# A change to a kernel

A Trainium2 kernel in Tile. Each change is traced through the code before it is run; then its result is given, and at the end why.

## The inputs

From the reference program:

~~~python
D_MODEL = 1024
BATCH = 1
SEQ = 1024
DEPTH = 1
DEC_BATCH = 8
DEC_SEQ = 1
PAST_LEN = 8192
PAGE_SIZE = 128
MIX_W = D_MODEL
POOL_W = MIX_W // 2
RWKV_W = MIX_W - POOL_W
POOL_WINDOWS = (2, 4, 8, 16)
N_POOL_GROUPS = len(POOL_WINDOWS)
POOL_GC = POOL_W // N_POOL_GROUPS
POOL_BUF = max(POOL_WINDOWS) - 1
HEAD_DIM = 64
N_HEADS = RWKV_W // HEAD_DIM
W_LORA = 64
A_LORA = 64
G_LORA = 128
SHIFT_W = 3 * RWKV_W + W_LORA + A_LORA + G_LORA
IN_W = POOL_W + SHIFT_W
D_FF = 4 * D_MODEL
RMS_EPS = 1e-6
GN_EPS = 64e-5
NORM_EPS = 1e-12
kernel_name = 'hymba_pool_rwkv7_decode_step'
_first_inputs = setup_inputs
_narrow_inputs = setup_inputs
~~~

The reference program's inputs, by name, type and shape:

~~~text
x_prompt: float32 [1, 1024, 1024]
x_sample: float32 [8, 1, 1024]
state_wkv: float32 [1, 8, 8, 64, 64]
state_shift: float32 [1, 8, 1, 1792]
state_pool: float32 [1, 8, 15, 512]
norm1_g: float32 [1, 1024]
w_in: float32 [1, 1024, 2304]
shift_mu: float32 [1, 1792]
pool_w: float32 [1, 4, 128, 128]
pool_scale: float32 [1, 512]
w0: float32 [1, 512]
w_lora_up: float32 [1, 64, 512]
a0: float32 [1, 512]
a_lora_up: float32 [1, 64, 512]
g_lora_up: float32 [1, 128, 512]
k_k: float32 [1, 512]
k_a: float32 [1, 512]
r_k: float32 [1, 8, 64]
ln_x_g: float32 [1, 512]
ln_x_b: float32 [1, 512]
w_out: float32 [1, 1024, 1024]
norm2_g: float32 [1, 1024]
w_up: float32 [1, 1024, 4096]
w_down: float32 [1, 4096, 1024]
norm_f_g: float32 [1024]
~~~

## The kernel

This version passes the check below. Parts that the changes do not touch are left out, as marked.

~~~python
from contextlib import ExitStack
import numpy as np
import concourse.bass as bass
from concourse import mybir
F32 = mybir.dt.float32
F32R = mybir.dt.float32r
AF = mybir.ActivationFunctionType
ALU = mybir.AluOpType
AX = mybir.AxisListType
PSUM = bass.MemoryType.PSUM
DRAM = bass.MemoryType.DRAM
P = 128
D = 1024
NP = 1024
NDEC = 8
T = NP + NDEC
BLK = [(0, 512), (512, 260), (772, 260)]
SEG = [(0, 256), (256, 256), (512, 256), (768, 264)]
HALF = [(0, 512), (512, 520)]
KT = D // P
NJ = 14
BIG = 1.0e38
LEAD = 600
LEADX = 300
LEADS = 1000
LEADW = 0
LEADE = 200
LEADI = 500
LEADJ = 500
NMA = 4
NRKV = 2
NWR = 4
NWH = 6
NX = 2
NXT = 8
NUT = 10
NXO = {"11": 2, "t2": 1, "21": 1, "t3": 1, "t1": 1, "22": 1, "t4": 1}
QUEUE = 1
ORDER = """R0 S0 R1 I0 S1 Q C0 R2 S2 I1 C1 R3 S3 I2 P00 P01 T I3 P02 L R4 C2 S4 C3 R5 S5 I4 R6 C4 S6 I5 R7 C5 S7 I6 C6 P10 I7 P11 P12 D"""
NBV = 3
NSEG = 4
V_G1, V_MU, V_PS, V_A0, V_KK, V_KA, V_RK, V_LG, V_LB, V_G2, V_GF, V_W0 = 0, 8, 22, 26, 30, 34, 38, 42, 46, 50, 58, 66
NVEC = 70
C_ID, C_MS, C_BO, C_CJ, C_ON, C_D = 0, 128, 256, 384, 512, 640
C_RC = C_D + 520
NCONST = C_RC + 64
# ... lines 47 to 62 left out
class Unit:
    def __init__(self, hp, half):
        self.hp, self.half = hp, half
        self.nm = f"{hp}_{half}"
        self.AR, self.RB, self.BKT, self.SV, self.bv = {}, {}, {}, {}, {}
def build(nc, tc, I, O, dbg=None):
    with ExitStack() as ctx:
        _build(ctx, nc, tc, I, O, dbg or {})
def _build(ctx, nc, tc, I, O, dbg):
    V, A, PE, SY, GP = nc.vector, nc.scalar, nc.tensor, nc.sync, nc.gpsimd
    def f32(ap):
        return ap.bitcast(F32)
    def act(out, in_, func=AF.Copy, bias=0.0, scale=1.0, **k):
        A.activation(out, in_, func, bias=bias, scale=scale, **k)
    def open_pool(stack, name, bufs=1, **k):
        return stack.enter_context(tc.tile_pool(name=name, bufs=bufs, **k))
    R = (slice(0, 64), slice(64, 128))
    QM = (A, GP, SY)[QUEUE]
# ... lines 81 to 84 left out
    ps_m = open_pool(ctx, "psm", 2, space=PSUM)
    dr = open_pool(ctx, "scratch", space=DRAM)
    mix_d = [[dr.tile([P, HALF[i][1]], F32, name=f"mix{k}_{i}") for i in range(2)] for k in range(KT)]
    cst = cp.tile([P, NCONST], F32, name="cst")
    vec = cp.tile([P, NVEC], F32, name="vec")
    SY.dma_start(vec, I["vecs"])
    ident = cst[:, C_ID:C_ID + 128]
    MS = cst[:, C_MS:C_MS + 128]
    BO = cst[:, C_BO:C_BO + 128]
    CJ = cst[:, C_CJ:C_CJ + 128]
    ON = cst[:, C_ON:C_ON + 128]
    DM = cst[:, C_D:C_D + 520]
    col = lambda base, i: vec[:, base + i:base + i + 1]
    sm = cp.tile([P, 4], F32, name="sm")
# ... lines 99 to 101 left out
    ona = cp.tile([P, 26], F32, name="ona")
    omu, oka, na0, nw0 = ona[:, 0:14], ona[:, 14:18], ona[:, 18:22], ona[:, 22:26]
# ... lines 104 to 106 left out
    V.tensor_scalar(na0, vec[:, V_A0:V_A0 + 4], -1.0, None, ALU.mult)
    def rstd(out, ps, ms, tmp):
        act(ms, ps, AF.Identity, bias=EPS6, scale=1.0 / D)
        act(tmp, ms, AF.Ln)
        act(out, tmp, AF.Exp, scale=-0.5)
        V.tensor_tensor(tmp, out, out, op=ALU.mult)
        V.scalar_tensor_tensor(tmp, tmp, -0.5, ms, ALU.mult, ALU.mult)
        V.scalar_tensor_tensor(out, tmp, 1.5, out, ALU.add, ALU.mult)
    def sigm(out, in_, bias, scale, last_bias=0.0):
        act(out, in_, AF.Exp, bias=bias, scale=scale)
        V.tensor_scalar(out, out, BIG, None, ALU.min)
        act(out, out, AF.Ln, bias=1.0)
        act(out, out, AF.Exp, scale=-1.0, bias=last_bias)
    def weights(src, into=None, q=GP):
        out = []
        n = int(np.prod(src.shape[1:]))
        for o in range(0, n, 512):
            w = min(512, n - o)
            raw = wp.tile([P, 512], F32, tag="wr", name="wr", bufs=NWR)
            if len(src.shape) > 2:
                q.dma_start(raw.rearrange("p (m c) -> p m c", c=P), src)
            else:
                q.dma_start(raw[:, :w], src[:, o:o + w])
            if into:
                h, l = into
            else:
                h = wp.tile([P, 512], F32R, tag="wh", name="wh", bufs=NWH)
                l = wp.tile([P, 512], F32R, tag="wl", name="wl", bufs=NWH)
            with tc.high_priority(offset=LEADW):
                act(h[:, :w], raw[:, :w])
                V.tensor_tensor(l[:, :w], raw[:, :w], f32(h[:, :w]), op=ALU.subtract)
            out += [(h[:, c:c + P], l[:, c:c + P]) for c in range(0, w, P)]
        return out
    def split(raw):
        h = wp.tile([P, 512], F32R, tag="wh", name="wh", bufs=NWH)
        l = wp.tile([P, 512], F32R, tag="wl", name="wl", bufs=NWH)
        act(h, raw)
        V.tensor_tensor(l, raw, f32(h), op=ALU.subtract)
        return h, l
    def gemm(ps, w, ops):
        n = 3 * len(ops)
        i = 0
        for (h, l), (mh, ml) in zip(w, ops):
            for lhs, rhs in ((h, mh), (h, ml), (l, mh)):
                PE.matmul(ps, lhs, rhs, start=i == 0, stop=i == n - 1)
                i += 1
    st_left, st_x, st_s = ExitStack(), ExitStack(), ExitStack()
    zp = open_pool(st_left, "zp", reuse_waits="tile")
    rcp = open_pool(st_left, "rcp", reuse_waits="tile")
    ps_c = open_pool(st_left, "psc", 1, space=PSUM)
    pcs = ps_c.tile([P, 512], F32, name="pcs")
    ps_i = open_pool(st_left, "psi", 1, space=PSUM)
    ps_y = open_pool(st_left, "psy", 2, space=PSUM)
    s1 = open_pool(st_s, "s1", reuse_waits="tile")
    pp = open_pool(st_x, "pp", side="right", reuse_waits="tile")
    xp = open_pool(st_x, "xp", side="right", reuse_waits="tile")
    big = lambda nm, t="u0": pp.tile([P, 536], F32, tag="p" + t, name=nm)
    X = {}
    def token_block(b):
        c0, n = SEG[b]
        xh = xp.tile([P, KT, 264], F32R, tag="xh", name=f"xh{b}", bufs=NX)
        xl = xp.tile([P, KT, 264], F32R, tag="xl", name=f"xl{b}", bufs=NX)
        rs = xp.tile([P, 264], F32, tag="rs", name=f"rs{b}", bufs=NX)
        X[b] = (xh, xl, rs)
        acc = big(f"acc{b}", "f" if b % 2 else "g")[:, :512].rearrange("p (k t) -> p k t", k=2)
        raw = []
        def parts(k):
            if b == 0:
                xr = big(f"xr{b}_{k}", ("u0", "u1", "d0", "d1")[k // 2])
            elif b == 1:
                xr = s1.tile([P, 512 if k > 2 else 520], F32, tag=("w", "a", "t", "kk")[k // 2], name=f"xr{b}_{k}")
            else:
                xr = wp.tile([P, 512], F32, tag="wr", name=f"xr{b}_{k}", bufs=NWR)
            xr = xr[:, :512].rearrange("p (k t) -> p k t", k=2)
            raw.append(xr)
            SY.dma_start(xr, I["xT"][:, k:k + 2, c0:c0 + 256])
            for i in range(2):
                x, g, h = xr[:, i, :], col(V_G1, k + i), xh[:, k + i, :256]
                act(h, x, scale=g)
                V.scalar_tensor_tensor(xl[:, k + i, :256], x, g, f32(h), ALU.mult, ALU.subtract)
        def square(k):
            xr = raw[k // 2]
            if k:
                act(xr, xr, AF.Square)
                V.tensor_tensor(acc, acc, xr, op=ALU.add)
            else:
                act(acc, xr, AF.Square)
        for k in range(0, KT, 2):
            parts(k)
            if b > 1:
                square(k)
            if b == 0 and k == 2:
                yield
        yield
        if b < 2:
            for k in range(0, KT, 2):
                square(k)
        ss = (ps_i if b < 2 else ps_d).tile([P, 512], F32, tag="i" if b < 2 else "d", name=f"ss{b}")
        for i in range(2):
            PE.matmul(ss[:, :256], ON, acc[:, i, :], start=i == 0, stop=i == 1)
        if b == 3:
            xd, xg = (s1.tile([P, KT, NDEC], F32, tag=x, name=f"xd{x}") for x in ("t", "kk"))
            SY.dma_start(xd, I["xT"][:, :, NP:])
            V.tensor_tensor(xg, xd, vec[:, V_G1:V_G1 + 8].unsqueeze(2).to_broadcast([P, KT, NDEC]), op=ALU.mult)
            act(xh[:, :, 256:264], xg)
            V.tensor_tensor(xl[:, :, 256:264], xg, f32(xh[:, :, 256:264]), op=ALU.subtract)
            V.tensor_tensor(xg, xd, xd, op=ALU.mult)
            V.tensor_reduce(xd[:, 0, :], xg.rearrange("p k b -> p b k"), axis=AX.X, op=ALU.add)
            PE.matmul(ss[:, 256:264], ON, xd[:, 0, :], start=True, stop=True)
        ms, t = (s1.tile([P, 264], F32, tag="pr", name=f"{x}{b}", bufs=3) for x in ("ms", "tt"))
        with tc.high_priority(offset=LEADX if b > 1 else 0):
            rstd(rs[:, :n], ss[:, :n], ms[:, :n], t[:, :n])
        yield
    def project_block(m, w, b, use):
        n = SEG[b][1]
        first = m == 17 and b < 2
        ps = (ps_y if first else ps_d).tile([P, 512], F32, tag="y" if first else "d", name=f"pj{m}_{b}")
        gemm(ps[:, :n], w, [(X[b][0][:, k, :n], X[b][1][:, k, :n]) for k in range(KT)])
        with tc.high_priority(offset=LEADE):
            use(b, n, ps, X[b][2])
    ahead, late = {}, {}
    def project(m, half, use):
        w = ahead.pop(m, None) or weights(I["w_in"][m])
        for b in (2 * half, 2 * half + 1):
            if b in late:
                with tc.high_priority(offset=LEADX):
                    next(late.pop(b))
            project_block(m, w, b, use)
    tailU = zp.tile([P, 4, 23], F32, name="tailU")
    tailS = zp.tile([P, NJ, 9], F32, name="tailS")
    prevT = zp.tile([P, NJ, NDEC], F32, name="prevT")
    carry = zp.tile([P, NJ], F32, name="carry")
    def shifted(j, half, out):
        mu = col(V_MU, j)
        def use(b, n, ps, rs):
            l0 = 256 * (b % 2)
            pr = s1.tile([P, 264], F32, tag="pr", name=f"pr{j}_{b}", bufs=3)
            V.tensor_tensor(pr[:, :n], ps[:, :n], rs[:, :n], op=ALU.mult)
            act(out[:, l0:l0 + n], pr[:, :n], scale=omu[:, j:j + 1])
            d = out[:, l0 + 1:l0 + 256]
            V.scalar_tensor_tensor(d, pr[:, 0:255], mu, d, ALU.mult, ALU.add)
            if b:
                d = out[:, l0:l0 + 1]
                V.scalar_tensor_tensor(d, carry[:, j:j + 1], mu, d, ALU.mult, ALU.add)
            if b < 3:
                act(carry[:, j:j + 1], pr[:, 255:256])
            else:
                d = out[:, l0 + 256:l0 + 264]
                V.scalar_tensor_tensor(d, prevT[:, j, :], mu, d, ALU.mult, ALU.add)
                act(tailS[:, j, :], pr[:, 255:264])
        project(4 + j, half, use)
    wup, aup, lol = (zp.tile([P, 512], F32R, name=x) for x in ("wup", "aup", "lol"))
    glu = zp.tile([P, 512], F32, name="glu")
    Zt = {}
    def low_rank(half):
        n = HALF[half][1]
        z0 = big(f"z0{half}", "f")
        zw, za = (zp.tile([P, 520], F32R, tag=x, name=f"{x}{half}") for x in ("zw", "za"))
        z1 = zp.tile([P, 520], F32, tag="z1", name=f"z1{half}", bufs=2)
        shifted(12, half, z0)
        shifted(13, half, z1)
        sigm(z0[0:64, :n], z0[0:64, :n], 0.0, 2.0)
# ... lines 269 to 274 left out
    def lora_up(ps, w, hp, z, r, cs):
        hcol = slice(hp * P, (hp + 1) * P)
        PE.matmul(ps, w[:, hcol], z[:, cs], start=True, stop=False)
        PE.matmul(ps, lol[r, hcol], z[r, cs], start=False, stop=True)
    dvec = zp.tile([P, 4, 5, NDEC], F32, name="dvec")
    rocol = zp.tile([P, 4, NDEC], F32, name="rocol")
    def rkv(U):
        U.k, U.r, U.v = (s1.tile([P, 520], F32, tag=x, name=f"{x}{U.nm}", bufs=NRKV) for x in "krv")
        for t, base in ((U.k, 4), (U.r, 0), (U.v, 8)):
            shifted(base + U.hp, U.half, t)
    Sf = [zp.tile([P, 64], F32, name=f"Sf{hp}") for hp in range(4)]
    def stage1(U):
        hp, nm = U.hp, U.nm
        zw, za, _ = Zt[U.half]
        U.gam = rcp.tile([P, 8], F32, tag="gam", name=f"gam{nm}", bufs=4)
        U.AA = rcp.tile([P, 8 * 64 + 16], F32, tag="AA", name=f"AA{nm}", bufs=2)
# ... lines 291 to 293 left out
        tmp = lambda x, w=512: s1.tile([P, w], F32, tag=x, name=f"{x}{nm}")
        psm = lambda x: ps_m.tile([P, 512], F32, tag="m", name=f"{x}{nm}")
# ... lines 296 to 309 left out
        t, kk = tmp("t"), tmp("kk")
        act(t, k, AF.Square, scale=col(V_KK, hp))
        pk = psm("pk")
        PE.matmul(pk, BO, t, start=True, stop=True)
        act(t, pk, AF.Ln, bias=EPS12)
        act(t, t, AF.Exp, scale=-0.5)
# ... lines 316 to 319 left out
        U.bv = rcp.tile([P, 512], F32, tag="bv", name=f"bv{nm}", bufs=NBV)
        V.scalar_tensor_tensor(U.bv, r, col(V_RK, hp), k, ALU.mult, ALU.mult)
        pb = psm("pb")
        PE.matmul(pb, BO, U.bv, start=True, stop=True)
        V.tensor_tensor(U.bv, pb, v, op=ALU.mult)
        act(a, w, AF.Exp)
        act(w, w, AF.Exp, scale=-1.0)
        Ep, Em = (x.rearrange("p (c t) -> p c t", t=65) for x in (w, a))
        act(U.gam, Ep[:, :, 64])
        for i in range(2):
# ... lines 330 to 333 left out
            AR, RB = U.AR[i], U.RB[i] = ARs[seg], RBs[seg]
# ... lines 335 to 340 left out
            for h in range(2):
                rr, ro = R[h], R[1 - h]
                psc = ps_m.tile([P, 4, 128], F32, tag="m", name=f"sc{nm}_{h}")
# ... lines 344 to 351 left out
            BKT = U.BKT[i] = rcp.tile([P, 4, 2, 64], F32, tag="BKT", name=f"BKT{nm}", bufs=NSEG)
            SV = U.SV[i] = rcp.tile([P, 4, 2, 64], F32, tag="SV", name=f"SV{nm}", bufs=NSEG)
            for h in range(2):
                rr = R[h]
                pt = ps_m.tile([P, 4, 128], F32, tag="m", name=f"bkt{nm}_{h}")
# ... lines 357 to 359 left out
            pv = ps_m.tile([P, 2, 128], F32, tag="m", name=f"vt{nm}")
# ... lines 361 to 366 left out
    ARs = [rcp.tile([P, 4, 2, 2, 64], F32, name=f"AR{i}") for i in range(NSEG)]
    RBs = [rcp.tile([P, 4, 2, 64], F32, name=f"RB{i}") for i in range(NSEG)]
    BK = rcp.tile([P, 4, 4, 64], F32, name="BK")
# ... lines 370 to 372 left out
    Xs = rcp.tile([64, 272], F32, name="Xs")
    Es = rcp.tile([64, 16, 48], F32, name="Es")
    TTs = [rcp.tile([P, 8, 2, 64], F32, name=f"TT{i}") for i in range(2)]
    blk_d = [dr.tile([32 * 2080], F32, name=f"blk{i}") for i in range(2)]
    inv_d = [dr.tile([8, 4, 32, 64], F32, name=f"inv{i}") for i in range(2)]
    parity = [0]
    def inverse_setup():
        V.memset(Xs, 0.0)
        for t in range(16):
            V.memset(Xs[:, 17 * t:17 * t + 1], 1.0)
        V.memset(Es, 0.0)
        for t in TTs:
            V.memset(t, 0.0)
        for d in inv_d:
            SY.dma_start(d[:, :, 16:32, 32:64].rearrange("c g i k -> (c g) i k"), Es[0:32, :, 0:32])
    def inverse(U):
        i2 = parity[0]
        parity[0] = 1 - i2
        blk, inv, TT = blk_d[i2], inv_d[i2], TTs[i2]
        AA = U.AA[:, 0:512].rearrange("p (c t) -> p c t", t=64)
        Dg = rcp.tile([64, 272], F32, tag="Dg", name=f"Dg{U.nm}")
        tm = rcp.tile([64, 512], F32, tag="tm", name=f"tm{U.nm}")
        tw = rcp.tile([64, 64], F32, tag="tw", name=f"tw{U.nm}")
# ... lines 396 to 401 left out
        with tc.high_priority(offset=LEADI):
            m = 1
            while m < 16:
                nb = 8 // m
                def quarter(x, r, c):
                    o = 16 * m * r + m * c
                    x = x.rearrange("p (b q) -> p b q", b=nb)[:, :, o:o + 16 * m]
                    return x.rearrange("p b (i c) -> p b i c", c=16)[:, :, :, 0:m]
# ... lines 410 to 412 left out
                else:
                    W = tw[:, :8 * m].rearrange("p (b i j) -> p b i j", b=nb, i=m)
# ... lines 415 to 430 left out
            X = Xs[:, 0:256].rearrange("p (t s) -> p t s", s=16)
            XT = X.rearrange("p t s -> p s t")
            act(Es[0:32, :, 0:16], XT[0:32])
            act(Es[32:64, :, 16:32], XT[32:64])
            act(Es[0:32, :, 32:48], X[0:32])
            act(Es[32:64, :, 32:48], XT[32:64])
            fl = lambda x: x.rearrange("c g i k -> (c g) i k")
            SY.dma_start(fl(inv[:, :, 0:16, 0:48]), Es[0:32])
            SY.dma_start(fl(inv[:, :, 16:32, 0:32]), Es[32:64, :, 0:32])
            SY.dma_start(fl(inv[:, :, 0:16, 48:64]), Es[32:64, :, 32:48])
            TX = rcp.tile([P, 8, 64], F32, tag="TX", name=f"TX{U.nm}")
            SY.dma_start(TX, inv.rearrange("c g r k -> (g r) c k"))
        with tc.high_priority(offset=LEADJ):
            pi = ps_i.tile([P, 512], F32, tag="i", name=f"pi{U.nm}")
# ... lines 445 to 451 left out
            Z = rcp.tile([P, 8, 16], F32, tag="Z", name=f"Z{U.nm}")
# ... lines 453 to 460 left out
            XB = rcp.tile([P, 8, 32], F32, tag="Dg", name=f"XB{U.nm}")
            V.transpose(XB, TX[:, :, 0:32])
            Z2 = rcp.tile([P, 8, 32], F32, tag="tm", name=f"Z2{U.nm}")
            RQ = [(slice(64 * h, 64 * h + 32), slice(64 * h + 32, 64 * h + 64)) for h in range(2)]
# ... lines 465 to 478 left out
    def chain(U):
        hp = U.hp
        z1 = Zt[U.half][2]
        for i in range(2):
            nm = f"{hp}_{2 * U.half + i}"
            AR, RB, BKT, SV, TT = U.AR[i], U.RB[i], U.BKT[i], U.SV[i], U.TT
# ... lines 485 to 490 left out
            pyp = ps_y.tile([P, 512], F32, tag="y", name=f"py{nm}")
            py = pyp.rearrange("p (c h t) -> p c h t", h=2, t=64)
            for c in range(4):
                g = 4 * i + c
                gn = f"{U.nm}_{g}"
                sg = rcp.tile([P, 2, 64], F32, tag="sg", name=f"sg{gn}", bufs=2)
# ... lines 497 to 502 left out
                Q = rcp.tile([P, 2, 64], F32, tag="Q", name=f"Q{gn}", bufs=2)
# ... lines 504 to 517 left out
            ys = rcp.tile([P, 256], F32, tag="ys", name=f"ys{nm}", bufs=2)
# ... lines 519 to 524 left out
    def post(hp, nm, ps, ys, n, bv, zg, out):
        pm, pv = ps[:, 256:512], ps[:, 0:256]
        PE.matmul(pm[:, :n], CJ, ys, start=True, stop=True)
        q = rcp.tile([P, 256], F32, tag="q", name=f"q{nm}", bufs=1)
# ... lines 529 to 537 left out
    def decode(dp):
# ... lines 539 to 542 left out
        da, dq, dk, dw, dy = (dp.tile([P, 4, 8], F32, tag=x, name=x) for x in ("da", "dq", "dk", "dw", "dy"))
        r2 = dp.tile([P, 4, 8, 2], F32, tag="r2", name="r2")
        i2 = dp.tile([P, 64], F32, tag="i2", name="i2")
        kk, b1, k, r, v = (dvec[:, :, q, :] for q in range(5))
        fl = lambda x: x.rearrange("p g b -> p (g b)")
        V.tensor_tensor(i2, ident[:, 0:64], ident[:, 64:128], op=ALU.add)
        V.memset(r2, 0.0)
        S = []
        for hp in range(4):
            S.append(dp.tile([P, 8, 64], F32, tag="S", name=f"dS{hp}", bufs=2))
            SY.dma_start(S[hp], I["state_wkvT"][:, hp])
        pt, pw = (ps_m.tile([P, 512], F32, tag="m", name=x) for x in ("pad", "pwd"))
# ... lines 555 to 559 left out
        V.tensor_tensor(da, o4(0), v4(V_A0), op=ALU.add)
# ... lines 561 to 563 left out
        act(dw, dw, AF.Exp, scale=-1.0)
        V.tensor_tensor(dk, k, v4(V_KK), op=ALU.mult)
        V.tensor_tensor(dq, dk, dk, op=ALU.mult)
        PE.matmul(pt[:, 64:96], BO, fl(dq), start=True, stop=True)
        act(dq, o4(64), AF.Ln, bias=EPS12)
        act(dq, dq, AF.Exp, scale=-0.5)
        V.tensor_tensor(kk, dk, dq, op=ALU.mult)
        V.tensor_tensor(b1, kk, da, op=ALU.mult)
        V.tensor_tensor(da, da, v4(V_KA), op=ALU.mult)
        V.tensor_tensor(da, da, bc4(oka), op=ALU.add)
        V.tensor_tensor(k, k, da, op=ALU.mult)
        V.tensor_tensor(dq, r, k, op=ALU.mult)
        V.tensor_tensor(dq, dq, v4(V_RK), op=ALU.mult)
        PE.matmul(pt[:, 128:160], BO, fl(dq), start=True, stop=True)
        V.tensor_tensor(rocol, o4(128), v, op=ALU.mult)
# ... lines 579 to 581 left out
        for hp in range(4):
            q5 = lambda q: dvec[:, hp, q, :]
            W, X2, T2 = (dp.tile([P, 8, 64], F32, tag=x, name=f"{x}{hp}") for x in ("dW", "dX", "dT"))
            pa, pv = (ps_m.tile([P, 512], F32, tag="m", name=f"{x}{hp}") for x in ("dpa", "dpv"))
# ... lines 586 to 604 left out
        pt = ps_m.tile([P, 512], F32, tag="m", name="ydT")
# ... lines 606 to 612 left out
        act(dq, dq, AF.Exp, scale=-0.5)
        V.tensor_tensor(da, o4(64), dq, op=ALU.mult)
        V.tensor_tensor(da, da, v4(V_LG), op=ALU.mult)
        V.tensor_tensor(da, da, rocol, op=ALU.add)
        V.tensor_tensor(da, da, v4(V_LB), op=ALU.add)
        V.tensor_tensor(da, da, o4(192), op=ALU.mult)
        for hp in range(4):
            SY.dma_start(mix_d[4 + hp][1][:, 512:520], da[:, hp, :])
    poold = zp.tile([P, 4, NDEC], F32, name="poold")
    ucar = zp.tile([P, 4, 16], F32, name="ucar")
    def pool_rows():
        sp = big("sp")
        SY.dma_start(sp[:, :480], I["state_poolT"])
        for g, win in enumerate((2, 4, 8, 16)):
            V.tensor_reduce(poold[:, g, :], sp[:, 120 * g:120 * g + 120].rearrange("p (b r) -> p b r", r=15)[:, :, 16 - win:15],
                            axis=AX.X, op=ALU.add)
        QM.dma_start(O["pool_s"], I["state_pool"][:, 1:15, :])
    def pool_group(g, half):
# ... lines 631 to 635 left out
        else:
            GP.memset(u[:, 0:16], 0.0)
        def use(b, n, ps, rs):
            l0 = 16 + 256 * (b % 2)
            V.tensor_tensor(u[:, l0:l0 + n], ps[:, :n], rs[:, :n], op=ALU.mult)
# ... lines 641 to 645 left out
        pw_sb = pp.tile([P, P], F32, tag="pw", name=f"pw{g}_{half}")
# ... lines 647 to 667 left out
        for o, w in ((0, 256), (256, n - 256)):
            ps = ps_m.tile([P, 512], F32, tag="m", name=f"po{g}_{half}_{o}")
# ... lines 670 to 673 left out
    def pools(half, part):
        if part == 0:
            groups[half] = [pool_group(g, half) for g in range(4)]
        for g in ((0, 1, 0, 1, 0, 1), (2, 3, 2, 3, 0, 1, 2, 3), (2, 3))[part]:
            next(groups[half][g], None)
    def tails():
        QM.dma_start(O["tailU"], tailU)
        QM.dma_start(O["tailS"], tailS)
    units = [Unit(n % 4, n // 4) for n in range(8)]
    starts = [token_block(b) for b in range(2)]
    ahead[16] = weights(I["w_in"][16, :, 0:512])
# ... lines 685 to 688 left out
    ahead[17] = weights(I["w_in"][17])
# ... lines 690 to 693 left out
    for w, r, src in ((wup, R[0], "w_lora_up"), (aup, R[1], "a_lora_up")):
        raw = wp.tile([P, 512], F32, tag="wr", name=f"r{src}", bufs=NWR)
# ... lines 696 to 698 left out
        V.tensor_tensor(lol[r], raw[r], f32(w[r]), op=ALU.subtract)
# ... lines 700 to 702 left out
    def lead_chain(U):
        with tc.high_priority(offset=LEAD):
            chain(U)
    def later_tokens():
        with tc.high_priority(offset=LEADX):
            late.update((b, token_block(b)) for b in (2, 3))
            next(late[2])
            ahead[16] = weights(I["w_in"][16])
            next(late[3])
    st_d = ExitStack()
    dec = []
    def decode_start():
        st_s.close()
        dec.append(decode(open_pool(st_d, "dp", reuse_waits="tile")))
        next(dec[0])
    calls = {"R": rkv, "S": stage1, "I": inverse, "C": lead_chain}
# ... lines 719 to 729 left out
    def open_x1(half):
        c0, n = HALF[half]
        xq = open_pool(ctx, f"x1{half}", side="right", reuse_waits="tile")
        x1.append(xq.tile([P, KT, n], F32, name=f"x1{half}"))
        for k in range(0, KT, 4):
            SY.dma_start(x1[half][:, k:k + 4, :], I["xT"][:, k:k + 4, c0:c0 + n])
    def x1s(m, c, n):
        h = int(c >= 512)
        return x1[h][:, m, c - 512 * h:c - 512 * h + n]
    def mixed(op, k, half, bufs):
        n = HALF[half][1]
        raw = op.tile([P, n], F32, tag="mr", name=f"mr{k}_{half}", bufs=bufs)
        h = op.tile([P, n], F32R, tag="mh", name=f"mh{k}_{half}", bufs=8)
        l = op.tile([P, n], F32R, tag="ml", name=f"ml{k}_{half}", bufs=8)
        SY.dma_start(raw, mix_d[k][half])
        act(h, raw)
        V.tensor_tensor(l, raw, f32(h), op=ALU.subtract)
        return h, l
    def out_block(m, w, ops, half, o, q):
        c = HALF[half][0] + o
        ps = ps_d.tile([P, 512], F32, tag="d", name=f"mx{half}_{m}_{o}_{len(ops)}")
        gemm(ps[:, :q], w, [(h[:, o:o + q], l[:, o:o + q]) for h, l in ops])
        d = x1s(m, c, q)
        V.tensor_tensor(d, ps[:, :q], d, op=ALU.add)
    lead_chain(units[7])
    open_x1(0)
    with tc.tile_pool(name="opa", bufs=1, side="right", reuse_waits="tile") as op:
        ops = [mixed(op, k, 0, NMA) for k in range(KT)]
        for m in range(KT):
# ... lines 759 to 761 left out
    for _ in dec:
        pass
    st_d.close()
    st_left.close()
    hq = open_pool(ctx, "h2", reuse_waits="tile")
    KIND = ("11", "t2", "21", "t3", "t1", "22", "t4")
    XO = [{}, {}]
    rs2 = hq.tile([P, T], F32, name="rs2")
    xtmp = lambda x, n: hq.tile([P, 260], F32, tag="xt", name=x, bufs=NXT)[:, :n]
    def norm2(c, n, tmp):
        ss = ps_m.tile([P, 512], F32, tag="m", name=f"ss2{c}")
        acc = tmp(f"acc2{c}")[:, :n]
        for m in range(KT):
            sq = tmp(f"sq2_{c}_{m}")[:, :n] if m else acc
            act(sq, x1s(m, c, n), AF.Square)
            if m:
                V.tensor_tensor(acc, acc, sq, op=ALU.add)
        PE.matmul(ss[:, :n], ON, acc, start=True, stop=True)
        rstd(rs2[:, c:c + n], ss[:, :n], tmp(f"ms2{c}")[:, :n], tmp(f"tt2{c}")[:, :n])
    def up_operands(half):
        c0, n = HALF[half]
        q = n // 2
        for i in KIND:
            XO[half][i] = [hq.tile([P, 4, 260], F32R, tag=f"x{i}{x}", name=f"x{i}{x}{half}", bufs=NXO[i]) for x in "hl"]
        def put(i, k, x):
            h, l = (t[:, k, :q] for t in XO[half][i])
            act(h, x)
            V.tensor_tensor(l, x, f32(h), op=ALU.subtract)
        for k in range(4):
            b = {}
            for i, (kk, o) in {"11": (k, c0), "12": (k, c0 + q), "22": (k + 4, c0 + q), "21": (k + 4, c0)}.items():
                b[i] = xtmp(f"b{i}_{k}_{half}", q)
                V.scalar_tensor_tensor(b[i], x1s(kk, o, q), col(V_G2, kk), rs2[:, o:o + q], ALU.mult, ALU.mult)
            for out, x, y in (("t1", "12", "11"), ("t2", "22", "t1"), ("t3", "22", "12"), ("t4", "21", "t2")):
                b[out] = b["12"] if out == "t3" else xtmp(f"{out}_{k}_{half}", q)
                V.tensor_tensor(b[out], b[x], b[y], op=ALU.subtract)
            for i in KIND:
                put(i, k, b[i])
    ups = {}
    def up_pair(p):
        half, f0 = p // 16, 2 * (p % 16)
        q = HALF[half][1] // 2
        X = XO[half]
        for f in (0, 1):
            ups[2 * p + f] = [mp.tile([P, 520], F32R, tag=f"u{x}", name=f"u{x}{2 * p + f}", bufs=6) for x in "hl"]
        a = {}
        for k in range(2):
            for f in range(2):
                i = f"{f + 1}{k + 1}"
                a[i] = mp.tile([P, 512], F32, tag=f"a{i}", name=f"a{i}_{p}")
                SY.dma_start(a[i], I["w_up"][f0 + f][:, 512 * k:512 * k + 512])
        for out, x, y, op in (("s3", "11", "21", ALU.subtract), ("s1", "21", "22", ALU.add), ("s2", "s1", "11", ALU.subtract),
                              ("s4", "12", "s2", ALU.subtract)):
            a[out] = mp.tile([P, 512], F32, tag=f"a{out}", name=f"a{out}_{p}")
            GP.tensor_tensor(a[out], a[x], a[y], op=op)
        tmp = lambda x: mp.tile([P, 260], F32, tag="u", name=f"{x}_{p}", bufs=NUT)[:, :q]
        banks = iter(range(7))
        def product(s, x):
            i = next(banks)
            ps = (ps_u if i % 3 else ps_m).tile([P, 512], F32, tag="u" if i % 3 else "m", name=f"b{i}_{p}")[:, :q]
            h, l = split(a[s])
            for k in range(4):
                c = slice(P * k, P * k + P)
                xh, xl = (t[:, k, :q] for t in X[x])
                for i, (lhs, rhs) in enumerate(((h, xh), (h, xl), (l, xh))):
                    PE.matmul(ps, lhs[:, c], rhs, start=k == i == 0, stop=k == 3 and i == 2)
            return ps
        def emit(f, j, c):
            cs = slice(j * q, j * q + q)
            uh, ul = (t[:, cs] for t in ups[2 * p + f])
            u = tmp(f"u{f}{j}")
            act(c, c, AF.Relu)
            act(u, c, AF.Square)
            act(uh, u)
            V.tensor_tensor(ul, u, f32(uh), op=ALU.subtract)
        def plus(x, s, ps):
            t = tmp(x)
            V.tensor_tensor(t, s, ps, op=ALU.add)
            return t
        ps = product("11", "11")
        p1 = tmp("p1")
        act(p1, ps)
        u2 = plus("u2", p1, product("s2", "t2"))
        emit(0, 0, plus("c11", p1, product("12", "21")))
        u3 = plus("u3", u2, product("s3", "t3"))
        ps = product("s1", "t1")
        u4 = plus("u4", u2, ps)
        emit(1, 1, plus("c22", u3, ps))
        emit(1, 0, plus("c21", u3, product("22", "t4")))
        emit(0, 1, plus("c12", u4, product("s4", "22")))
    ps_u = open_pool(ctx, "psu", 4, space=PSUM)
    with tc.tile_pool(name="opb", bufs=1, reuse_waits="tile") as op:
        ops = [mixed(op, k, 1, 3) for k in range(KT - 1)]
        for m in range(KT):
# ... lines 856 to 858 left out
        norm2(0, 512, lambda x: op.tile([P, 512], F32, tag="n2", name=x, bufs=2))
        up_operands(0)
        last = [mixed(op, KT - 1, 1, 3)]
        w7 = [w for m in (0, 4) for w in weights(I["w_out"][m:m + 4, :, (KT - 1) * P:].rearrange("m p c -> p m c"))]
        for m in range(KT):
            for o in (0, 260):
                out_block(m, w7[m:m + 1], last, 1, o, 260)
    mp = open_pool(ctx, "mlp", reuse_waits="tile")
    tmp = lambda x, t="u": mp.tile([P, 512], F32, tag="v" + t, name=x, bufs=2 if t == "u" else 1)
    MB = [[BLK[0]], BLK[1:]]
    def down(g, m, blk, w):
        c, n = blk
        half = int(c > 0)
        o = c - 512 * half
        ps = ps_d.tile([P, 512], F32, tag="d", name=f"dn{g}_{m}_{c}")
        gemm(ps[:, :n], w, [tuple(t[:, o:o + n] for t in ups[32 * half + 4 * g + j]) for j in range(4)])
        d = x1s(m, c, n)
        V.tensor_tensor(d, ps[:, :n], d, op=ALU.add)
    def final(b, m, rs):
        c, n = BLK[b]
        h = int(b > 0)
        d = x1s(m, c, n)
        V.scalar_tensor_tensor(d, d, col(V_GF, m), rs, ALU.mult, ALU.mult)
        k = 2 if b == 2 else 4
        if m % k == k - 1:
            o = c - 512 * h
            (A if m == 3 else SY).dma_start(O["yT"][:, m + 1 - k:m + 1, c:c + n], x1[h][:, m + 1 - k:m + 1, o:o + n])
    def final_scale(b, ss):
        c, n = BLK[b]
        rs = mp.tile([P, 512], F32, tag="rs3", name=f"rs3{b}", bufs=2)[:, :n]
        rstd(rs, ss[:, :n], tmp(f"ms3{b}")[:, :n], tmp(f"tt3{b}")[:, :n])
        return [(b, m, rs) for m in range(KT)]
# ... lines 891 to 894 left out
    for G in range(15):
        half, g = G // 8, G % 8
        if G != 7:
            up_pair(2 * G + 2)
        else:
            up_operands(1)
        for m in range(KT):
# ... lines 902 to 904 left out
        if G == 7:
            up_pair(2 * G + 2)
        up_pair(2 * G + 3)
        if G == 7:
            c, n = BLK[0]
            ss = ps_m.tile([P, 512], F32, tag="m", name="ss30")
            acc = tmp("acc30", "acc")
            for m in range(KT):
                sq = tmp(f"sq3_0_{m}") if m else acc
                act(sq, x1s(m, c, n), AF.Square)
                if m:
                    V.tensor_tensor(acc, acc, sq, op=ALU.add)
            PE.matmul(ss, ON, acc, start=True, stop=True)
            for x in final_scale(0, ss):
                final(*x)
    w7 = [[hq.tile([P, 4, 260], F32R, tag=f"x{i}{x}", name=f"w7{i}{x}", bufs=NXO[i]).rearrange("p k t -> p (k t)")[:, :512]
           for x in "hl"] for i in KIND[:4]]
    ws = [weights(I["w_down"][7, m], None if m < 4 else w7[m - 4], q=SY) for m in range(KT)]
    pending = []
    for b in (1, 2):
        c, n = BLK[b]
        ss = ps_u.tile([P, 512], F32, tag="u", name=f"ss3{b}")
        acc = tmp(f"acc3{c}", "acc")[:, :n]
# ... lines 928 to 942 left out
        pending += final_scale(b, ss)
    for q in pending:
        final(*q)
OUTS = {
# ... lines 947 to 949 left out
def layout(inp):
# ... lines 951 to 953 left out
    A = {}
# ... lines 955 to 959 left out
    A["w_in"] = tiles(g("w_in")[0]).reshape(18, P, D)
# ... lines 961 to 972 left out
def program(A, dbg=()):
    import concourse.bacc as bacc
    import concourse.tile as tile
    nc = bacc.Bacc("TRN2", target_bir_lowering=False, num_devices=1)
    I = {n: nc.dram_tensor(f"in_{n}", a.shape, F32, kind="ExternalInput").ap() for n, a in A.items()}
    O = {n: nc.dram_tensor(f"out_{n}", s, F32, kind="ExternalOutput").ap() for n, s in OUTS.items()}
    G = {n: nc.dram_tensor(f"dbg_{n}", s, F32, kind="ExternalOutput").ap() for n, s in dbg}
    with tile.TileContext(nc) as tc:
        build(nc, tc, I, O, G)
    return nc
def kernel(**inputs):
    from concourse.bass_utils import run_bass_kernel_spmd as run
    A = layout(inputs)
    nc = program(A)
    r = run(nc, [{f"in_{n}": a for n, a in A.items()}], core_ids=[0]).results[0]
    return outputs({n: r[f"out_{n}"] for n in OUTS})
def outputs(o):
    y = o["yT"].transpose(2, 1, 0).reshape(T, D)
    rows = lambda t: t.transpose(2, 1, 0).reshape(t.shape[2], -1)
    shift, pool = rows(o["tailS"]), rows(o["tailU"])
    return (
        y[:NP].reshape(1, NP, D), y[NP:].reshape(NDEC, 1, D),
        o["wkv_p"].reshape(1, 1, 8, 64, 64).transpose(0, 1, 2, 4, 3),
        shift[0].reshape(1, 1, 1, NJ * P), pool[:15].reshape(1, 1, 15, 512),
        o["wkv_s"].reshape(2, 64, 4, NDEC, 64).transpose(3, 2, 0, 4, 1).reshape(1, NDEC, 8, 64, 64), shift[1:].reshape(1, 8, 1, NJ * P),
        np.concatenate([o["pool_s"], pool[15:, None]], axis=1)[None],
    )
~~~

## The check

Each version is built for the chip and then run in the instruction-level simulator with its race detector on. The run must end, and the outputs must be finite and agree with the reference within bounds. A version can fail by a data race, a semaphore race, a deadlock, NaN or inf, wrong values, a read of memory that it has not written, or a refusal by the build. The simulator fills memory that was never written with NaN and refuses most reads of bytes that still belong to an earlier tile. Tile gives a tile its slot at its first write; tiles of one tag take their slots in the order in which the code first writes them, while other ready work may be reordered; a deadlock over slots is found when the kernel is built.

## Change 1, to the kernel above

~~~diff
--- before.py
+++ after.py
@@ -34,7 +34,6 @@
 NX = 2
 NXT = 8
 NUT = 10
-NXO = {"11": 2, "t2": 1, "21": 1, "t3": 1, "t1": 1, "22": 1, "t4": 1}
 QUEUE = 1
 ORDER = """R0 S0 R1 I0 S1 Q C0 R2 S2 I1 C1 R3 S3 I2 P00 P01 T I3 P02 L R4 C2 S4 C3 R5 S5 I4 R6 C4 S6 I5 R7 C5 S7 I6 C6 P10 I7 P11 P12 D"""
 NBV = 3
@@ -164,10 +163,13 @@
     X = {}
     def token_block(b):
         c0, n = SEG[b]
-        xh = xp.tile([P, KT, 264], F32R, tag="xh", name=f"xh{b}", bufs=NX)
-        xl = xp.tile([P, KT, 264], F32R, tag="xl", name=f"xl{b}", bufs=NX)
-        rs = xp.tile([P, 264], F32, tag="rs", name=f"rs{b}", bufs=NX)
+        xh = xp.tile([P, KT, 266], F32R, tag="xh", name=f"xh{b}", bufs=NX)
+        xl = xp.tile([P, KT, 266], F32R, tag="xl", name=f"xl{b}", bufs=NX)
+        rs = xp.tile([P, 266], F32, tag="rs", name=f"rs{b}", bufs=NX)
         X[b] = (xh, xl, rs)
+        if b:
+            for t, q in zip(X[b][:2], X[b - 1]):
+                act(t[:, :, 0:2], f32(q[:, :, 256:258]))
         acc = big(f"acc{b}", "f" if b % 2 else "g")[:, :512].rearrange("p (k t) -> p k t", k=2)
         raw = []
         def parts(k):
@@ -181,9 +183,9 @@
             raw.append(xr)
             SY.dma_start(xr, I["xT"][:, k:k + 2, c0:c0 + 256])
             for i in range(2):
-                x, g, h = xr[:, i, :], col(V_G1, k + i), xh[:, k + i, :256]
+                x, g, h = xr[:, i, :], col(V_G1, k + i), xh[:, k + i, 2:258]
                 act(h, x, scale=g)
-                V.scalar_tensor_tensor(xl[:, k + i, :256], x, g, f32(h), ALU.mult, ALU.subtract)
+                V.scalar_tensor_tensor(xl[:, k + i, 2:258], x, g, f32(h), ALU.mult, ALU.subtract)
         def square(k):
             xr = raw[k // 2]
             if k:
@@ -208,52 +210,61 @@
             xd, xg = (s1.tile([P, KT, NDEC], F32, tag=x, name=f"xd{x}") for x in ("t", "kk"))
             SY.dma_start(xd, I["xT"][:, :, NP:])
             V.tensor_tensor(xg, xd, vec[:, V_G1:V_G1 + 8].unsqueeze(2).to_broadcast([P, KT, NDEC]), op=ALU.mult)
-            act(xh[:, :, 256:264], xg)
-            V.tensor_tensor(xl[:, :, 256:264], xg, f32(xh[:, :, 256:264]), op=ALU.subtract)
+            act(xh[:, :, 258:266], xg)
+            V.tensor_tensor(xl[:, :, 258:266], xg, f32(xh[:, :, 258:266]), op=ALU.subtract)
             V.tensor_tensor(xg, xd, xd, op=ALU.mult)
             V.tensor_reduce(xd[:, 0, :], xg.rearrange("p k b -> p b k"), axis=AX.X, op=ALU.add)
             PE.matmul(ss[:, 256:264], ON, xd[:, 0, :], start=True, stop=True)
         ms, t = (s1.tile([P, 264], F32, tag="pr", name=f"{x}{b}", bufs=3) for x in ("ms", "tt"))
-        with tc.high_priority(offset=LEADX if b > 1 else 0):
-            rstd(rs[:, :n], ss[:, :n], ms[:, :n], t[:, :n])
+        with tc.high_priority(offset=LEADX if b == 2 else 0):
+            rstd(rs[:, 2:n + 2], ss[:, :n], ms[:, :n], t[:, :n])
+            if b:
+                act(rs[:, 0:2], X[b - 1][2][:, 256:258])
         yield
-    def project_block(m, w, b, use):
-        n = SEG[b][1]
+    def project_block(m, w, b, use, o=2):
+        n = SEG[b][1] + 2 - o
         first = m == 17 and b < 2
         ps = (ps_y if first else ps_d).tile([P, 512], F32, tag="y" if first else "d", name=f"pj{m}_{b}")
-        gemm(ps[:, :n], w, [(X[b][0][:, k, :n], X[b][1][:, k, :n]) for k in range(KT)])
+        gemm(ps[:, :n], w, [(X[b][0][:, k, o:o + n], X[b][1][:, k, o:o + n]) for k in range(KT)])
         with tc.high_priority(offset=LEADE):
-            use(b, n, ps, X[b][2])
+            use(b, n, ps, X[b][2][:, o:])
     ahead, late = {}, {}
+    def project_later():
+        ws = [ahead.pop(m) for m in (16, 17)]
+        for b in (2, 3):
+            next(late.pop(b))
+            if b == 2:
+                next(late[3])
+            for w, (m, use) in zip(ws, hold):
+                project_block(m, w, b, use, 0)
+    hold = []
     def project(m, half, use):
+        if m > 15 and half:
+            hold.append((m, use))
+            return
         w = ahead.pop(m, None) or weights(I["w_in"][m])
         for b in (2 * half, 2 * half + 1):
             if b in late:
                 with tc.high_priority(offset=LEADX):
                     next(late.pop(b))
-            project_block(m, w, b, use)
+            project_block(m, w, b, use, 0 if b else 2)
     tailU = zp.tile([P, 4, 23], F32, name="tailU")
     tailS = zp.tile([P, NJ, 9], F32, name="tailS")
     prevT = zp.tile([P, NJ, NDEC], F32, name="prevT")
-    carry = zp.tile([P, NJ], F32, name="carry")
     def shifted(j, half, out):
         mu = col(V_MU, j)
         def use(b, n, ps, rs):
             l0 = 256 * (b % 2)
-            pr = s1.tile([P, 264], F32, tag="pr", name=f"pr{j}_{b}", bufs=3)
-            V.tensor_tensor(pr[:, :n], ps[:, :n], rs[:, :n], op=ALU.mult)
-            act(out[:, l0:l0 + n], pr[:, :n], scale=omu[:, j:j + 1])
-            d = out[:, l0 + 1:l0 + 256]
-            V.scalar_tensor_tensor(d, pr[:, 0:255], mu, d, ALU.mult, ALU.add)
-            if b:
-                d = out[:, l0:l0 + 1]
-                V.scalar_tensor_tensor(d, carry[:, j:j + 1], mu, d, ALU.mult, ALU.add)
-            if b < 3:
-                act(carry[:, j:j + 1], pr[:, 255:256])
-            else:
+            f = 0 if b else 2
+            pr = s1.tile([P, 266], F32, tag="pr", name=f"pr{j}_{b}", bufs=3)
+            V.tensor_tensor(pr[:, f:f + n], ps[:, :n], rs[:, :n], op=ALU.mult)
+            act(out[:, l0:l0 + SEG[b][1]], pr[:, 2:f + n], scale=omu[:, j:j + 1])
+            d = out[:, l0 + f // 2:l0 + 256]
+            V.scalar_tensor_tensor(d, pr[:, 1 + f // 2:257], mu, d, ALU.mult, ALU.add)
+            if b == 3:
                 d = out[:, l0 + 256:l0 + 264]
                 V.scalar_tensor_tensor(d, prevT[:, j, :], mu, d, ALU.mult, ALU.add)
-                act(tailS[:, j, :], pr[:, 255:264])
+                act(tailS[:, j, :], pr[:, 257:266])
         project(4 + j, half, use)
     wup, aup, lol = (zp.tile([P, 512], F32R, name=x) for x in ("wup", "aup", "lol"))
     glu = zp.tile([P, 512], F32, name="glu")
@@ -265,6 +276,8 @@
         z1 = zp.tile([P, 520], F32, tag="z1", name=f"z1{half}", bufs=2)
         shifted(12, half, z0)
         shifted(13, half, z1)
+        if half:
+            project_later()
         sigm(z0[0:64, :n], z0[0:64, :n], 0.0, 2.0)
         V.tensor_scalar(z0[0:64, :n], z0[0:64, :n], -2.0, 1.0, ALU.mult, ALU.add)
         for z, r, q in ((zw, R[0], R[1]), (za, R[1], R[0])):
@@ -371,7 +384,7 @@
     for t in (*ARs, *RBs, BK):
         GP.memset(t, 0.0)
     Xs = rcp.tile([64, 272], F32, name="Xs")
-    Es = rcp.tile([64, 16, 48], F32, name="Es")
+    Es = rcp.tile([64, 16, 32], F32, name="Es")
     TTs = [rcp.tile([P, 8, 2, 64], F32, name=f"TT{i}") for i in range(2)]
     blk_d = [dr.tile([32 * 2080], F32, name=f"blk{i}") for i in range(2)]
     inv_d = [dr.tile([8, 4, 32, 64], F32, name=f"inv{i}") for i in range(2)]
@@ -384,7 +397,8 @@
         for t in TTs:
             V.memset(t, 0.0)
         for d in inv_d:
-            SY.dma_start(d[:, :, 16:32, 32:64].rearrange("c g i k -> (c g) i k"), Es[0:32, :, 0:32])
+            for x in (d[:, :, 16:32, 0:32], d[:, :, 16:32, 32:64], d[:, :, 0:16, 16:48]):
+                SY.dma_start(x.rearrange("c g i k -> (c g) i k"), Es[0:32])
     def inverse(U):
         i2 = parity[0]
         parity[0] = 1 - i2
@@ -430,14 +444,13 @@
                 m *= 2
             X = Xs[:, 0:256].rearrange("p (t s) -> p t s", s=16)
             XT = X.rearrange("p t s -> p s t")
-            act(Es[0:32, :, 0:16], XT[0:32])
-            act(Es[32:64, :, 16:32], XT[32:64])
-            act(Es[0:32, :, 32:48], X[0:32])
-            act(Es[32:64, :, 32:48], XT[32:64])
+            act(Es[:, :, 0:16], XT)
+            act(Es[0:32, :, 16:32], X[0:32])
             fl = lambda x: x.rearrange("c g i k -> (c g) i k")
-            SY.dma_start(fl(inv[:, :, 0:16, 0:48]), Es[0:32])
-            SY.dma_start(fl(inv[:, :, 16:32, 0:32]), Es[32:64, :, 0:32])
-            SY.dma_start(fl(inv[:, :, 0:16, 48:64]), Es[32:64, :, 32:48])
+            SY.dma_start(fl(inv[:, :, 0:16, 0:16]), Es[0:32, :, 0:16])
+            SY.dma_start(fl(inv[:, :, 0:16, 32:48]), Es[0:32, :, 16:32])
+            SY.dma_start(fl(inv[:, :, 16:32, 16:32]), Es[32:64, :, 0:16])
+            SY.dma_start(fl(inv[:, :, 0:16, 48:64]), Es[32:64, :, 0:16])
             TX = rcp.tile([P, 8, 64], F32, tag="TX", name=f"TX{U.nm}")
             SY.dma_start(TX, inv.rearrange("c g r k -> (g r) c k"))
         with tc.high_priority(offset=LEADJ):
@@ -708,7 +721,7 @@
             late.update((b, token_block(b)) for b in (2, 3))
             next(late[2])
             ahead[16] = weights(I["w_in"][16])
-            next(late[3])
+            ahead[17] = weights(I["w_in"][17])
     st_d = ExitStack()
     dec = []
     def decode_start():
@@ -728,9 +741,11 @@
     st_x.close()
     x1 = []
     def open_x1(half):
-        c0, n = HALF[half]
+        n = HALF[half][1]
         xq = open_pool(ctx, f"x1{half}", side="right", reuse_waits="tile")
         x1.append(xq.tile([P, KT, n], F32, name=f"x1{half}"))
+    def load_x1(half):
+        c0, n = HALF[half]
         for k in range(0, KT, 4):
             SY.dma_start(x1[half][:, k:k + 4, :], I["xT"][:, k:k + 4, c0:c0 + n])
     def x1s(m, c, n):
@@ -755,6 +770,7 @@
     open_x1(0)
     with tc.tile_pool(name="opa", bufs=1, side="right", reuse_waits="tile") as op:
         ops = [mixed(op, k, 0, NMA) for k in range(KT)]
+        load_x1(0)
         for m in range(KT):
             out_block(m, weights(I["w_out"][m]), ops, 0, 0, 512)
             next(dec, None)
@@ -782,23 +798,32 @@
         c0, n = HALF[half]
         q = n // 2
         for i in KIND:
-            XO[half][i] = [hq.tile([P, 4, 260], F32R, tag=f"x{i}{x}", name=f"x{i}{x}{half}", bufs=NXO[i]) for x in "hl"]
+            XO[half][i] = [hq.tile([P, 4, 260], F32R, tag=f"x{i}{x}", name=f"x{i}{x}{half}") for x in "hl"]
         def put(i, k, x):
             h, l = (t[:, k, :q] for t in XO[half][i])
             act(h, x)
             V.tensor_tensor(l, x, f32(h), op=ALU.subtract)
         for k in range(4):
             b = {}
-            for i, (kk, o) in {"11": (k, c0), "12": (k, c0 + q), "22": (k + 4, c0 + q), "21": (k + 4, c0)}.items():
+            def normed(i, kk, o):
                 b[i] = xtmp(f"b{i}_{k}_{half}", q)
                 V.scalar_tensor_tensor(b[i], x1s(kk, o, q), col(V_G2, kk), rs2[:, o:o + q], ALU.mult, ALU.mult)
-            for out, x, y in (("t1", "12", "11"), ("t2", "22", "t1"), ("t3", "22", "12"), ("t4", "21", "t2")):
-                b[out] = b["12"] if out == "t3" else xtmp(f"{out}_{k}_{half}", q)
+            def less(i, x, y, out):
                 V.tensor_tensor(b[out], b[x], b[y], op=ALU.subtract)
-            for i in KIND:
-                put(i, k, b[i])
+                put(i, k, b[out])
+            normed("11", k, c0)
+            put("11", k, b["11"])
+            normed("21", k + 4, c0)
+            put("21", k, b["21"])
+            normed("12", k, c0 + q)
+            less("t1", "12", "11", "11")
+            normed("22", k + 4, c0 + q)
+            put("22", k, b["22"])
+            less("t2", "22", "11", "11")
+            less("t3", "22", "12", "12")
+            less("t4", "21", "11", "21")
     ups = {}
-    def up_pair(p):
+    def up_pair(p, between=()):
         half, f0 = p // 16, 2 * (p % 16)
         q = HALF[half][1] // 2
         X = XO[half]
@@ -813,7 +838,7 @@
         for out, x, y, op in (("s3", "11", "21", ALU.subtract), ("s1", "21", "22", ALU.add), ("s2", "s1", "11", ALU.subtract),
                               ("s4", "12", "s2", ALU.subtract)):
             a[out] = mp.tile([P, 512], F32, tag=f"a{out}", name=f"a{out}_{p}")
-            GP.tensor_tensor(a[out], a[x], a[y], op=op)
+            V.tensor_tensor(a[out], a[x], a[y], op=op)
         tmp = lambda x: mp.tile([P, 260], F32, tag="u", name=f"{x}_{p}", bufs=NUT)[:, :q]
         banks = iter(range(7))
         def product(s, x):
@@ -838,12 +863,17 @@
             t = tmp(x)
             V.tensor_tensor(t, s, ps, op=ALU.add)
             return t
+        between = iter(between)
         ps = product("11", "11")
         p1 = tmp("p1")
         act(p1, ps)
+        next(between, None)
+        emit(0, 0, plus("c11", p1, product("12", "21")))
+        next(between, None)
         u2 = plus("u2", p1, product("s2", "t2"))
-        emit(0, 0, plus("c11", p1, product("12", "21")))
+        next(between, None)
         u3 = plus("u3", u2, product("s3", "t3"))
+        next(between, None)
         ps = product("s1", "t1")
         u4 = plus("u4", u2, ps)
         emit(1, 1, plus("c22", u3, ps))
@@ -852,19 +882,19 @@
     ps_u = open_pool(ctx, "psu", 4, space=PSUM)
     with tc.tile_pool(name="opb", bufs=1, reuse_waits="tile") as op:
         ops = [mixed(op, k, 1, 3) for k in range(KT - 1)]
+        norm2(0, 512, lambda x: op.tile([P, 512], F32, tag="n2", name=x, bufs=2))
+        up_operands(0)
         for m in range(KT):
             w = weights(I["w_out"][m, :, :(KT - 1) * P])
             for o in (0, 260):
                 out_block(m, w, ops, 1, o, 260)
-        norm2(0, 512, lambda x: op.tile([P, 512], F32, tag="n2", name=x, bufs=2))
-        up_operands(0)
         last = [mixed(op, KT - 1, 1, 3)]
         w7 = [w for m in (0, 4) for w in weights(I["w_out"][m:m + 4, :, (KT - 1) * P:].rearrange("m p c -> p m c"))]
         for m in range(KT):
             for o in (0, 260):
                 out_block(m, w7[m:m + 1], last, 1, o, 260)
     mp = open_pool(ctx, "mlp", reuse_waits="tile")
-    tmp = lambda x, t="u": mp.tile([P, 512], F32, tag="v" + t, name=x, bufs=2 if t == "u" else 1)
+    tmp = lambda x, t="u": mp.tile([P, 260], F32, tag="v" + t, name=x, bufs=2 if t == "u" else 1)
     MB = [[BLK[0]], BLK[1:]]
     def down(g, m, blk, w):
         c, n = blk
@@ -874,50 +904,52 @@
         gemm(ps[:, :n], w, [tuple(t[:, o:o + n] for t in ups[32 * half + 4 * g + j]) for j in range(4)])
         d = x1s(m, c, n)
         V.tensor_tensor(d, ps[:, :n], d, op=ALU.add)
-    def final(b, m, rs):
-        c, n = BLK[b]
-        h = int(b > 0)
+    def final(blk, m, rs):
+        c, n = blk
+        h = int(c >= 512)
         d = x1s(m, c, n)
         V.scalar_tensor_tensor(d, d, col(V_GF, m), rs, ALU.mult, ALU.mult)
-        k = 2 if b == 2 else 4
+        k = 2 if c == 772 else 4
         if m % k == k - 1:
             o = c - 512 * h
             (A if m == 3 else SY).dma_start(O["yT"][:, m + 1 - k:m + 1, c:c + n], x1[h][:, m + 1 - k:m + 1, o:o + n])
-    def final_scale(b, ss):
-        c, n = BLK[b]
-        rs = mp.tile([P, 512], F32, tag="rs3", name=f"rs3{b}", bufs=2)[:, :n]
-        rstd(rs, ss[:, :n], tmp(f"ms3{b}")[:, :n], tmp(f"tt3{b}")[:, :n])
-        return [(b, m, rs) for m in range(KT)]
+    def final_scale(blk, ss):
+        c, n = blk
+        rs = mp.tile([P, 260], F32, tag="rs3", name=f"rs3{c}", bufs=2)[:, :n]
+        rstd(rs, ss[:, :n], tmp(f"ms3{c}")[:, :n], tmp(f"tt3{c}")[:, :n])
+        return [(blk, m, rs) for m in range(KT)]
     up_pair(0)
     for c, n in BLK[1:]:
         norm2(c, n, tmp)
     up_pair(1)
-    for G in range(15):
+    def downs(G, ms):
         half, g = G // 8, G % 8
-        if G != 7:
-            up_pair(2 * G + 2)
-        else:
-            up_operands(1)
-        for m in range(KT):
+        for m in ms:
             w = weights(I["w_down"][g, m], q=SY)
             for blk in MB[half]:
                 down(g, m, blk, w)
+            yield
+    for G in range(15):
+        first, rest = downs(G, range(4)), downs(G, range(4, 8))
         if G == 7:
-            up_pair(2 * G + 2)
-        up_pair(2 * G + 3)
+            up_operands(1)
+            for _ in first:
+                pass
+        up_pair(2 * G + 2, rest if G == 7 else first)
+        up_pair(2 * G + 3, () if G == 7 else rest)
         if G == 7:
-            c, n = BLK[0]
-            ss = ps_m.tile([P, 512], F32, tag="m", name="ss30")
-            acc = tmp("acc30", "acc")
-            for m in range(KT):
-                sq = tmp(f"sq3_0_{m}") if m else acc
-                act(sq, x1s(m, c, n), AF.Square)
-                if m:
-                    V.tensor_tensor(acc, acc, sq, op=ALU.add)
-            PE.matmul(ss, ON, acc, start=True, stop=True)
-            for x in final_scale(0, ss):
-                final(*x)
-    w7 = [[hq.tile([P, 4, 260], F32R, tag=f"x{i}{x}", name=f"w7{i}{x}", bufs=NXO[i]).rearrange("p k t -> p (k t)")[:, :512]
+            for c in (0, 256):
+                ss = ps_m.tile([P, 512], F32, tag="m", name=f"ss30{c}")[:, :256]
+                acc = tmp(f"acc30{c}", "acc")[:, :256]
+                for m in range(KT):
+                    sq = tmp(f"sq3_{c}_{m}")[:, :256] if m else acc
+                    act(sq, x1s(m, c, 256), AF.Square)
+                    if m:
+                        V.tensor_tensor(acc, acc, sq, op=ALU.add)
+                PE.matmul(ss, ON, acc, start=True, stop=True)
+                for x in final_scale((c, 256), ss):
+                    final(*x)
+    w7 = [[hq.tile([P, 4, 260], F32R, tag=f"x{i}{x}", name=f"w7{i}{x}").rearrange("p k t -> p (k t)")[:, :512]
            for x in "hl"] for i in KIND[:4]]
     ws = [weights(I["w_down"][7, m], None if m < 4 else w7[m - 4], q=SY) for m in range(KT)]
     pending = []
@@ -940,7 +972,7 @@
             for q in pending:
                 final(*q)
             pending = []
-        pending += final_scale(b, ss)
+        pending += final_scale(BLK[b], ss)
     for q in pending:
         final(*q)
 OUTS = {
~~~

### Trace

1. Hunks in order.
 - `NXO` is removed.
 - `token_block`: `xh`, `xl`, `rs` go from 264 to 266 columns. Columns 0:2 are copied from the previous block and tokens move to 2:258 (decode to 258:266).
 - `rstd` writes `rs[:, 2:n + 2]`, then `rs[:, 0:2]` is copied.
 - `project_block` gains `o=2`; `project_later` and `hold` are new; `project` passes `0 if b else 2`.
 - `carry` goes; `shifted` uses a 266-wide `pr`.
 - `low_rank` calls `project_later` in half 1.
 - `Es` shrinks to 32 columns, with other setup and result DMAs.
 - `later_tokens` loads `ahead[17]` instead of stepping block 3.
 - `open_x1` keeps only the tile; the new `load_x1` has the DMAs, called as `load_x1(0)`.
 - `up_operands` works in place with one buffer per tag; `up_pair` takes `between`; its sums move from GP to V.
 - `norm2(0)` and `up_operands(0)` move ahead of the first `opb` loop.
 - `tmp` and `rs3` narrow to 260; `final` takes a block; the downs become generators; the last norm of half 0 splits in two.

2. Halo copies. `act(t[:, :, 0:2], f32(q[:, :, 256:258]))` reads tokens 254 and 255 of the previous block, since tokens sit at 2:258. `zip(X[b][:2], X[b - 1])` stops after `xh`, `xl`. For b = 1 this needs every k of block 0 written earlier in the code; the stepping of `starts` is in left-out lines 685 to 688 and 690 to 693, so that order is not settled here. For b = 2, 3 it is visible: block 3 starts in `project_later`, after block 2's parts. `xh2` reuses `xh0`'s slot and reads `xh1`; `xh3` reuses `xh1`'s slot after that copy. No cycle.

3. `shifted`. b = 0: o = 2, n = 256, f = 2; `pr[:, 2:258]` is written, `out[:, 1:256]` adds `pr[:, 2:257]`, 255 on both sides. b = 1: o = 0, n = 258, f = 0; `out[:, 256:512]` takes `pr[:, 2:258]` and adds `pr[:, 1:257]`, 256 on both sides. b = 3: n = 266; `out[:, 256:520]` takes `pr[:, 2:266]`, 264 columns; `pr[:, 257:266]` gives the nine tail columns. 266 fp32 is under one bank's 512. The carry is correctly replaced.

4. Does the pool's `use`, which still writes `u[:, l0:l0 + n]`, receive two extra columns? It would if it went through `project`. Its call is in left-out lines 641 to 645. `project` and `project_later` both pass `o` explicitly, so the default `o=2` has a purpose only for another caller, and with it n stays 256 or 264. Left open, with no fault shown.

5. `project_later`. `hold` gets (16, use) and (17, use); both weight sets were put in `ahead`, four of six `wh` and `wl` slots. Block 2's second step, block 3's parts, two projections, block 3's second step, two projections. Can `acc3`, on tag `pf`, block `z01` on the same single slot? `z01`'s first write comes from block 2's `use` and waits for the matmul that reads `acc3`. That matmul needs `acc3` and a `d` bank; `pj16_2` and `pj17_2` leave their banks through `pr`, not through `z0`. `pr12_2` keeps one of three `pr` slots, leaving two for `pr13_2` and then `ms3`, `tt3`. The matmul proceeds and frees the slot; no cycle.

6. `Es`. Setup zeroes rows 16:32 at columns 0:64 and rows 0:16 at 16:48; each source and destination is [32, 16, 32]. Results: rows 0:16 get XT[0:32] at 0:16, X[0:32] at 32:48, XT[32:64] at 48:64; rows 16:32 get XT[32:64] at 16:32. The previous matrix had the same values and zeros in the same places. Closed by the new set-up line and the four new result `SY.dma_start` lines.

7. `open_x1`. The new body ends at `x1.append(xq.tile([P, KT, n], F32, name=f"x1{half}"))`, and the loads from `I["xT"]` are only in `load_x1`. `load_x1(0)` follows the first `ops`, ahead of the first `out_block` of half 0. So x1[0] is written before `d = x1s(m, c, q)` reads it.

8. Who writes x1[1]? `x1s` indexes `x1[1]` for c ≥ 512, so the second tile must be opened by a call to `open_x1(1)`. Of lines 759 to 761 the diff's context shows 759 and 760 (`out_block(...)`, `next(dec, None)`); 761 is unseen and is the likely place of that call. Whatever it holds, the diff does not alter it. The name `load_x1` is absent from the passing code, so no unchanged line can call it, and the only added call is `load_x1(0)`. No added line writes x1[1] in another way: the writers are `out_block`, `down` and `final`, each an in-place update.

9. Follow the first use. In `opb`, `norm2(0, 512, ...)` and `up_operands(0)` touch only c < 512, hence x1[0]. Then `out_block(m, w, ops, 1, o, 260)` with m = 0, o = 0 has c = 512 and `d = x1[1][:, 0, 0:260]`. The line `V.tensor_tensor(d, ps[:, :q], d, op=ALU.add)` reads these 260 columns per partition as its second input. Their load used to be in `open_x1(1)`; now nothing wrote them. The read meets bytes never written, or bytes of the closed right-side pools. This does not depend on schedule.

10. Remaining places. `up_operands`: 11 becomes t1 = 12 − 11, then t2 = 22 − t1; 12 becomes t3 = 22 − 12; 21 becomes t4 = 21 − t2; 11, t1 and 21 each after its `put` (12 has none). Right. With one buffer, `up_operands(1)` at G = 7 follows all of pairs 0 to 15, so the readers of half 0 can finish.

11. `up_pair(2 * G + 3, rest)`: six `uh` slots hold four tiles of G and two of pair 2G+2. `emit(0, 0, ...)` waits for a tile of G that the downs for m = 5 to 7, later in code, still read. These downs need weights and `d` banks, not the emitted tiles; the blocked emit holds only `tmp` slots, out of ten. Four `next` calls consume m = 4 to 7. No cycle appears. `V.tensor_tensor` on SBUF operands at partition 0 is legal. `tmp` at 260 covers n = 260 and 256.

12. Ranking: the missing load of x1[1] is certain on every schedule and reached in the first residual add of half 1. Steps 2 and 4 stay open only through left-out lines. The expected first failure is the read of x1[1], memory that has not been written; had the NaN been let through, it would spread into y.

Verdict before the run: it reads memory that it has not written, or goes out of bounds (chance of passing: 4 in 100).

### Result

The version read memory that it had not written, or went out of bounds.

~~~text
RuntimeError: Attempt to read data for sbuf tensor x11_7047 (id: 817) accessed memory that's potentially conflicting with
  - ml0_0_6516 (line 758, 
~~~

## Trying a fix

Steps 8 and 9 found it: x11_7047 (id 817) is x1[1]. Line 758 belongs to the conflicting earlier tile ml0_0_6516, of the closed opa pool; the message is cut there. Supply load_x1(1) after opb's ops, before its first out_block, as half 0 does.

~~~diff
--- before.py
+++ after.py
@@ -883,4 +883,5 @@
     with tc.tile_pool(name="opb", bufs=1, reuse_waits="tile") as op:
         ops = [mixed(op, k, 1, 3) for k in range(KT - 1)]
+        load_x1(1)
         norm2(0, 512, lambda x: op.tile([P, 512], F32, tag="n2", name=x, bufs=2))
         up_operands(0)
~~~

Two DMAs write all eight k planes of the 520-column x1[1] before any residual add reads it, and Tile makes them wait for the opa tiles on those bytes. No tile or space is added. The loads follow seven mixed loads on the same queue, whose sources come earlier in the code, so no cycle shows. The remaining risk is a second fault in the MLP or final norm, which the first error hid; the printed arithmetic there looks right. Chance of passing: 85 in 100.

The patched version passed the check.

The pass confirms that the absent load was the fault and that no second one hid behind it in this check; the patched version was not run on a chip. The patch cures the fault: x1[1] gets its residual input, and the change's split of tile and load stays. It gives up no part of the change. The call could also stand right after the `norm2` and `up_operands` calls, which touch only half 0; that place was not tried.

## Why change 1 failed

The rule that decides the case is the check's own: the simulator refuses most reads of bytes that still belong to an earlier tile, this add's among them, so the bytes that an in-place add reads must have been written for that tile first, here by a load. Before the change, `open_x1` made the tile and loaded it in one call, so no opened half could go without its input.

A chip would be harmed too, by the code alone (not run): the add would take stale bytes in place of x, and half 1 of `yT` would be wrong.

The trace in hindsight. Steps 8 and 9 decided it and hold: `load_x1` is a new name, so no unchanged line can call it, and the first half-1 `out_block` reads 260 columns from c = 512. Step 9 left open never-written bytes or "bytes of the closed right-side pools"; the message settles the second. Step 8 guessed that a left-out line holds the call that opens the second tile; the tile's name in the message confirms that it is opened, though not at which line. Steps 2 and 4 stayed open on left-out lines; the patched version passes without touching the halo copies or the pool's `use`, so neither fails the check. The same pass bears out the no-cycle findings of steps 5 and 11.

To carry over. When a change moves the load out of a function that also makes the tile, count the calls of both halves: each tile opened needs its load, or another write of the same bytes, before its first read, and an in-place update is a read.
